# A change to a kernel

A Trainium2 kernel in raw Bass. Each change is traced through the code before it is run; then its result is given, and at the end why.

## The inputs

From the reference program:

~~~python
D_MODEL = 4096
BATCH = 1
SEQ = 256
DEPTH = 2
HEAD_DIM = 128
D_MIX = D_MODEL
BRANCH_WIDTH = D_MIX // 4
GLA_HEADS = BRANCH_WIDTH // HEAD_DIM
GLA_DK = HEAD_DIM // 2
GLA_DV = HEAD_DIM
GLA_RANK = 16
GLA_TAU = 16.0
GLA_CHUNK = 64
SWA_HEADS = BRANCH_WIDTH // HEAD_DIM
SWA_KV_HEADS = SWA_HEADS // 4
SWA_GROUP = SWA_HEADS // SWA_KV_HEADS
SWA_WINDOW = 128
DIFF_HEADS = BRANCH_WIDTH // HEAD_DIM
DIFF_DQK = HEAD_DIM // 2
DIFF_DV = HEAD_DIM
Q_BLOCK = 128
LRU_WIDTH = BRANCH_WIDTH
LRU_BLOCKS = BRANCH_WIDTH // HEAD_DIM
LRU_BLOCK_DIM = LRU_WIDTH // LRU_BLOCKS
LRU_C = 8.0
CONV_WIDTH = 4
NORM_EPS = 1e-6
IN_SPLITS = (
    GLA_HEADS * GLA_DK, GLA_HEADS * GLA_DK, GLA_HEADS * GLA_DV, GLA_RANK,
    SWA_HEADS * HEAD_DIM, SWA_KV_HEADS * HEAD_DIM, SWA_KV_HEADS * HEAD_DIM,
    DIFF_HEADS * 2 * DIFF_DQK, DIFF_HEADS * 2 * DIFF_DQK, DIFF_HEADS * DIFF_DV,
    LRU_WIDTH, D_MIX,
)
D_IN = sum(IN_SPLITS)
kernel_name = 'hybrid_parallel_heads_block'
~~~

The reference program's inputs, by name, type and shape:

~~~text
x: float32 [1, 256, 4096]
norm_w: float32 [2, 4096]
w_in: float32 [2, 4096, 11792]
w_out: float32 [2, 4096, 4096]
gla_w_up: float32 [2, 16, 512]
gla_b_up: float32 [2, 512]
gla_norm_w: float32 [2, 128]
swa_q_norm: float32 [2, 128]
swa_k_norm: float32 [2, 128]
swa_sinks: float32 [2, 8]
diff_q_norm: float32 [2, 64]
diff_k_norm: float32 [2, 64]
diff_lq1: float32 [2, 64]
diff_lk1: float32 [2, 64]
diff_lq2: float32 [2, 64]
diff_lk2: float32 [2, 64]
diff_out_norm: float32 [2, 128]
lru_conv_w: float32 [2, 4, 1024]
lru_conv_b: float32 [2, 1024]
lru_w_r: float32 [2, 8, 128, 128]
lru_b_r: float32 [2, 1024]
lru_w_i: float32 [2, 8, 128, 128]
lru_b_i: float32 [2, 1024]
lru_lambda: float32 [2, 1024]
~~~

## The kernel

This version passes the check below. Parts that the changes do not touch are left out, as marked.

~~~python
import math
from contextlib import ExitStack
import concourse.bass as bass
from concourse import mybir
F32 = mybir.dt.float32
F32R = mybir.dt.float32r
ALU = mybir.AluOpType
ACT = mybir.ActivationFunctionType
AX = mybir.AxisListType
P = 128
def hybrid_trunk(nc, x, norm_w, w_in, w_out, gla_w_up, gla_b_up, gla_norm_w,
                 swa_q_norm, swa_k_norm, swa_sinks, diff_q_norm, diff_k_norm,
                 diff_lq1, diff_lk1, diff_lq2, diff_lk2, diff_out_norm,
                 lru_conv_w, lru_conv_b, lru_w_r, lru_b_r, lru_w_i, lru_b_i, lru_lambda, out):
    DEPTH, D, D_IN = w_in.shape
    SEQ = x.shape[1]
    T = SEQ // P
    KT = D // P
    NC = 512
    KG = 2
    NG = KT // KG
    RING = 4
    RANK = gla_w_up.shape[1]
    BW = D // 4
    DK = 64
    HEADS = BW // P
# ... lines 27 to 44 left out
    Q_NORM, Q_LRU, Q_SQ, Q_SK, Q_DQ, Q_DK, Q_LAM, Q_YS, Q_SINK, Q_SLOPE, NQ = \
        0, 32, 104, 105, 106, 107, 108, 112, 144, 152, 160
    ctx = ExitStack()
    with ctx:
        def sb(name, shape, dt=F32):
            return ctx.enter_context(nc.sbuf_tensor(name, shape, dt))
        def sem(name):
            return ctx.enter_context(nc.semaphore(name))
        ahi = sb("act_hi", [P, KT, SEQ], F32R)
        alo = sb("act_lo", [P, KT, SEQ], F32R)
        F = sb("act_T", [P, KT * SEQ])
        Y = sb("mix_Y", [P, T, D])
# ... lines 57 to 60 left out
        wa_hi = sb("wa_hi", [P, KT, RANK], F32R)
        wa_lo = sb("wa_lo", [P, KT, RANK], F32R)
        ident = sb("ident", [P, P])
# ... lines 64 to 67 left out
        par = sb("par", [P, DEPTH, NQ])
        pc = sb("par_now", [P, NQ])
        rstd = sb("rstd", [P, T])
        ssq = sb("ssq", [P, T, 8])
        dist_swa = sb("dist_swa", [P, 3 * P])
        small = sb("small", [P, 64])
        cst = sb("cst", [P, 4])
        one, eps, tiny = cst[:, 0:1], cst[:, 1:2], cst[:, 2:3]
        MIX = sb("mix", [P, 4352])
# ... lines 77 to 82 left out
        def cut(base, size):
            return MIX[:, base:base + size]
        g_e, g_l1, g_g = cut(0, 256), cut(256, 256), cut(512, 256)
        g_eb, g_enb, g_es = cut(768, 256), cut(1024, 256), cut(1280, 256)
        g_qd, g_kd = cut(1536, 256), cut(1792, 256)
        g_ks = F[:, 4096:4608].rearrange("p (t c n) -> p t c n", t=T, c=2)
        g_q0, g_q1, g_kT = F[:, 4608:4864], F[:, 4864:5120], F[:, 5120:5376]
        g_S = F[:, 5376:5888].rearrange("p (k n) -> p k n", k=4)
        g_AT = F[:, 5888:6400]
# ... lines 92 to 98 stand in the diff
        s_qn, s_qT = cut(0, 256), cut(256, 256)
        s_s, s_p, s_pT = cut(512, 384), cut(896, 384), cut(1280, 384)
        s_sm = small[:, 0:16]
        s_sq = cut(1664, 256)
        l_x = cut(1920, 260)
        l_xc = cut(2180, 256)
        l_ri = cut(2436, 512)
# ... lines 106 to 120 left out
        x_old = cut(0, 1024).rearrange("p (t n) -> p t n", t=T)
        x_new = cut(1024, 1024).rearrange("p (t n) -> p t n", t=T)
        x_sq = cut(2048, 512)
        main = [ctx.enter_context(nc.psum_tensor(f"main{t}", [P, NC], F32)) for t in range(T)]
        M = [ctx.enter_context(nc.psum_tensor(f"mixer{k}", [P, NC], F32)) for k in range(6)]
        setup_in = sem("setup_in")
        consts = sem("consts")
        par_turned = sem("par_turned")
        par_copied = sem("par_copied")
        par_math = sem("par_math")
        par_act = sem("par_act")
        now_ready = sem("now_ready")
        w_landed = [sem(f"w_landed{s}") for s in range(RING // 2)]
        w_hi = sem("w_hi_ready")
        w_lo = sem("w_lo_ready")
        w_used = sem("w_used")
        a_hi = sem("act_hi_ready")
        a_lo = sem("act_lo_ready")
        main_ready = sem("main_ready")
        main_free = sem("main_free")
        pool_passed, pe_passed = sem("pool_passed"), sem("pe_passed")
        routed = sem("routed")
        wa_landed, wa_hi_s, wa_lo_s = sem("wa_landed"), sem("wa_hi_ready"), sem("wa_lo_ready")
# ... lines 144 to 152 stand in the diff
        L = {n: sem("lru_" + n) for n in
# ... lines 154 to 159 stand in the diff
        block = ctx.enter_context(nc.Block())
        def ds(i, n):
            return bass.ds(i, n)
        def no_hooks(g):
            pass
        @block.sync
        def _(sp):
            def weight_chunk(n, src):
                for g in range(NG):
                    sp.wait_ge(w_lo, n * NG + (g + 1))
                    sp.dma_start(raw[:, g % RING, :, :], src(g)).then_inc(w_landed[g % RING // 2], 16)
# ... lines 171 to 176 stand in the diff
                                          (9, 6, C_DIFF), (15, 8, C_GATE)):
                    with sp.Fori(0, count) as i:
                        weight_chunk(n0 + i + first, from_in(layer, i * NC + col))
                with sp.Fori(0, 8) as i:
                    weight_chunk(n0 + i + O0, lambda g: w_out[
                        layer, g * KG * P:(g + 1) * KG * P, ds(i * NC, NC)].rearrange(
                            "(k p) n -> p k n", p=P))
            sp.wait_ge(x_stored, 16 * 8 * (DEPTH + 1))
        @block.gpsimd
        def _(pool):
# ... lines 187 to 209 stand in the diff
            pool.memset(chunk1[:, :], 0.0).then_inc(consts, 1)
            pool.iota(dist[:, 0:P], pattern=[[-1, P]], base=0, channel_multiplier=1,
                      allow_small_or_imprecise_dtypes=True).then_inc(consts, 1)
            pool.iota(dist[:, P:3 * P], pattern=[[-1, 2 * P]], base=P, channel_multiplier=1,
                      allow_small_or_imprecise_dtypes=True).then_inc(consts, 1)
            pool.memset(par[:, :, Q_LAM + 1:Q_YS], 0.0)
            for h in range(HEADS):
                pool.memset(par[:, :, Q_SLOPE + h:Q_SLOPE + h + 1], -2.0 ** -(h + 1.0)).then_inc(consts, 1)
            pool.wait_ge(consts, 6 + HEADS)
            pool.affine_select(out=ident[:, :], in_=ident[:, :], compare_op=ALU.not_equal, fill=1.0,
                               base=0, pattern=[[-1, P]], channel_multiplier=1).then_inc(consts, 1)
            pool.affine_select(out=tri[:, :], in_=tri[:, :], compare_op=ALU.is_ge, fill=0.0,
                               base=0, pattern=[[1, P]], channel_multiplier=-1).then_inc(consts, 1)
            pool.affine_select(out=suf[:, :], in_=suf[:, :], compare_op=ALU.is_gt, fill=0.0,
                               base=0, pattern=[[-1, P]], channel_multiplier=1).then_inc(consts, 1)
            pool.affine_select(out=dist[:, 0:P], in_=dist[:, 0:P], compare_op=ALU.is_ge, fill=MASKED,
                               base=0, pattern=[[-1, P]], channel_multiplier=1).then_inc(consts, 1)
            pool.affine_select(out=dist[:, P:3 * P], in_=dist[:, P:3 * P], compare_op=ALU.is_ge,
                               fill=MASKED, base=P, pattern=[[-1, 2 * P]],
                               channel_multiplier=1).then_inc(consts, 1)
            pool.wait_ge(consts, 11 + HEADS)
            pool.memset(tri[0:DK, DK:P], 0.0).then_inc(consts, 1)
# ... lines 232 to 250 stand in the diff
            def hand_rx(layer, n):
                u = layer * 8 + n
                after(routed, layer * ROUTED + n + 9)
                after(L["turned"], u + 1)
                pool.tensor_copy(l_rx.rearrange("p (t n) -> p t n", t=T),
                                 Y[:, :, ds(n * P + 3 * BW, P)]).then_inc(L["rx"], 1)
            def mask_intra(layer, i):
                u = layer * 4 + i
                AT = g_AT.rearrange("p (u i) -> p u i", u=4)
                after(G["ATcopied"], u + 1)
                pool.affine_select(out=AT, in_=AT, compare_op=ALU.is_ge, fill=0.0, base=0,
                                   pattern=[[0, 4], [1, P]], channel_multiplier=-1).then_inc(G["ATmasked"], 1)
# ... lines 263 to 276 stand in the diff
                    mask_intra(layer, i)
                    route(layer, i + 4, Y[:, :, ds(i * NC + BW, NC)])
                mask_intra(layer, 2)
                route(layer, 6, skv)
                mask_intra(layer, 3)
                for first, dst in ((0, lambda i: Y[:, :, ds(i * NC + 3 * BW, NC)]),
# ... lines 283 to 285 left out
                    if first == 4:
                        after(G["y"], layer * 4 + 5)
                    with pool.Fori(0, 2) as i:
                        route(layer, i + 7 + first, dst(i))
                        hand_rx(layer, i + first)
                after(DF["y"], layer * 8 + 9)
# ... lines 292 to 298 stand in the diff
            def a_split_hi(s, g, first, scale, ready, base):
                act.wait_ge(ready, base)
                for k in range(KG * g, KG * g + KG):
                    ins = act.activation(ahi[:, k, :], F[:, k * SEQ:(k + 1) * SEQ], ACT.Copy,
                                         scale=pc[:, scale + k:scale + k + 1])
                ins.then_inc(a_hi, 1)
            def chunk(n, hooks=no_hooks, before=no_hooks):
                for g in range(NG):
                    before(g)
                    if g % 2 == 0:
                        act.wait_ge(w_landed[g % RING // 2], n * (32 * (NG // RING)) + 32 * (g // RING + 1))
                        act.wait_ge(w_used, n * NG + (g + 2))
                    act.activation(whi[:, g % RING, :, :], raw[:, g % RING, :, :], ACT.Copy).then_inc(w_hi, 1)
                    hooks(g)
            def evac(n, func):
                act.wait_ge(main_ready, n + 1)
                act.activation(stage[:, 0, :], main[0][:, :], func, scale=rstd[:, 0:1]).then_inc(main_free, 1)
                act.wait_ge(w_used, n * NG + (NG + RING))
                act.activation(stage[:, 1, :], main[1][:, :], func, scale=rstd[:, 1:2]).then_inc(main_free, 1)
# ... lines 318 to 323 left out
                evac(layer * CHUNKS + j + ROUTED, ACT.Silu)
                act.preload_act_table_set("natural_log_exp_and_others")
            def rsqrt(dst, src, n, ln, done, u):
                act.activation(dst, src, ACT.Ln, scale=1.0 / n, bias=eps[:, :]).then_inc(ln, 1)
                act.wait_ge(ln, u)
                act.activation(dst, dst, ACT.Exp, scale=-0.5).then_inc(done, 1)
# ... lines 330 to 336 stand in the diff
                    act.activation(g_l1, g_e, ACT.Ln, bias=one[:, :]).then_inc(G["l1"], 1)
                if g == 6:
                    act.wait_ge(G["sums"], u + 1)
                    act.activation(g_eb, M[1][:, 0:256], ACT.Exp)
                    act.activation(g_enb, M[1][:, 0:256], ACT.Exp, scale=-1.0)
                    act.activation(g_es, M[1][:, 256:512], ACT.Exp).then_inc(G["exps"], 1)
                    act.activation(g_dec, M[2][:, 0:4], ACT.Exp).then_inc(G["dec"], 1)
                if g == 10:
                    act.wait_ge(G["turned"], u + 1)
                    act.activation(g_q0[0:DK, :], M[3][0:DK, 0:256], ACT.Copy)
                    act.activation(g_q1[DK:P, :], M[3][DK:P, 0:256], ACT.Copy)
                    act.activation(g_kT, M[3][:, 256:512], ACT.Copy).then_inc(G["qkT"], 1)
                if g == 15:
                    act.wait_ge(G["o"], u + 1)
                    act.activation(g_sq, M[1][:, :], ACT.Square).then_inc(G["sq"], 1)
                    act.wait_ge(G["ssq"], u + 1)
                    rsqrt(g_rs[:, 4:8], g_rs[:, 0:4], P, G["ln"], G["rstd"], u + 1)
            def swa(u, g):
                if g == 1:
                    act.wait_ge(S["ssq"], u + 1)
                    rsqrt(s_sm[:, 2:4], s_sm[:, 0:2], P, S["ln"], S["rstd"], u + 1)
                if g == 7:
                    act.wait_ge(S["turned"], u + 1)
                    act.activation(s_qT, M[0][:, 0:256], ACT.Copy, scale=pc[:, Q_SQ:Q_SQ + 1]).then_inc(S["qT"], 1)
                if g == 10:
                    act.wait_ge(S["neg"], u + 1)
                    act.activation(s_p[:, 0:P], s_s[:, 0:P], ACT.Exp, bias=s_sm[:, 6:7],
                                   accum_out=s_sm[:, 8:9])
                    act.activation(s_p[:, P:3 * P], s_s[:, P:3 * P], ACT.Exp, bias=s_sm[:, 7:8],
                                   accum_out=s_sm[:, 9:10]).then_inc(S["p"], 1)
# ... lines 367 to 392 left out
            def diff(u, col, s):
# ... lines 394 to 396 left out
                if s == "turned":
                    act.wait_ge(DF["turned"], u + 1)
                    act.activation(d_q[0][0:DK, :], M[0][0:DK, 0:256], ACT.Copy, scale=pc[0:DK, Q_DQ:Q_DQ + 1])
                    act.activation(d_q[1][DK:P, :], M[0][DK:P, 0:256], ACT.Copy, scale=pc[DK:P, Q_DQ:Q_DQ + 1])
                    act.activation(d_kT, M[0][:, 256:512], ACT.Copy, scale=pc[:, Q_DK:Q_DK + 1]).then_inc(DF["qkT"], 1)
# ... lines 402 to 410 left out
                if s == "out":
                    act.wait_ge(DF["o"], u + 1)
                    for t in range(T):
                        ins = act.activation(d_osq[:, t * P:(t + 1) * P], M[4][:, t * P:(t + 1) * P], ACT.Square,
                                             accum_out=small[:, 26 + t:27 + t])
# ... lines 416 to 419 left out
                    for t in range(T):
                        ins = act.activation(Y[:, t, ds(col, P)], M[4][:, t * P:(t + 1) * P], ACT.Copy,
                                             scale=small[:, 28 + t:29 + t])
                    ins.then_inc(DF["y"], 1)
            def gate_out(layer, j, g, hooks=(8, 10)):
                if g in hooks:
                    half = hooks.index(g)
                    act.wait_ge(gate_T, layer * 16 + (j * 2 + half + 1))
                    act.activation(F[:, ds(j * 1024 + half * 512, 512)], M[5][:, :], ACT.Copy).then_inc(gate_F, 1)
            def square_x(f, i):
                act.wait_ge(x_added, f + 2)
                for t in range(T):
                    act.wait_ge(x_squared, f * T + (t + 1))
                    act.activation(x_sq, x_new[:, t, :], ACT.Square,
                                   accum_out=ssq[:, t, ds(i, 1)]).then_inc(x_squared, 1)
            def copy_x(f, i, half):
                act.wait_ge(x_T, f * 2 + half + 1)
                act.activation(F[:, ds(i * 1024 + half * 512, 512)], M[half][:, :], ACT.Copy).then_inc(x_F, 1)
            def finish_x(f, i):
                square_x(f, i)
                for half in range(2):
                    copy_x(f, i, half)
            act.preload_act_table_set("natural_log_exp_and_others")
            act.sem_inc(main_free, T)
# ... lines 444 to 459 stand in the diff
                    a_split_hi(layer * 2, g, 0, Q_NORM, x_F, layer * 16 + (g + 3))
                def split_y(g):
# ... lines 462 to 481 stand in the diff
                            evac_raw(layer, i + 3)
                        gla(layer * 4 + i, g)
                    chunk(n0 + i + B0, hooks_b)
                act.wait_ge(K["ssq"], layer + 1)
                rsqrt(s_sm[:, 4:8], s_sm[:, 0:4], P, K["ln"], K["rstd"], layer + 1)
                act.wait_ge(K["turned"], layer + 1)
                act.activation(kT_swa, M[0][:, :], ACT.Copy, scale=pc[:, Q_SK:Q_SK + 1]).then_inc(K["kT"], 1)
# ... lines 489 to 530 left out
        def _(dve):
            def a_split_lo(s, g, scale):
                dve.wait_ge(a_hi, s * NG + (g + 1))
                for k in range(KG * g, KG * g + KG):
                    ins = dve.scalar_tensor_tensor(
                        out=alo[:, k, :], in0=F[:, k * SEQ:(k + 1) * SEQ], scalar=pc[:, scale + k:scale + k + 1],
                        in1=ahi[:, k, :].bitcast(F32), op0=ALU.mult, op1=ALU.subtract)
                ins.then_inc(a_lo, 1)
            def chunk(n, hooks=no_hooks, before=no_hooks):
                for g in range(NG):
                    before(g)
                    dve.wait_ge(w_hi, n * NG + (g + 1))
                    dve.tensor_tensor(wlo[:, g % RING, :, :], raw[:, g % RING, :, :],
                                      whi[:, g % RING, :, :].bitcast(F32), ALU.subtract).then_inc(w_lo, 1)
                    hooks(g)
# ... lines 546 to 554 stand in the diff
                    q = gq[:, :, ds(i * P, P)]
                    k = gk[:, :, ds(i * P, P)]
                    v3 = lambda a: a.rearrange("p (t n) -> p t n", t=T)
                    dve.scalar_tensor_tensor(out=v3(g_qd), in0=q, scalar=DK ** -0.5, in1=v3(g_eb),
                                             op0=ALU.mult, op1=ALU.mult)
                    dve.tensor_tensor(v3(g_kd), k, v3(g_enb), ALU.mult).then_inc(G["qkd"], 1)
# ... lines 561 to 564 left out
                    ins.then_inc(G["kst"], 1)
                if g == 10:
                    dve.wait_ge(G["U"], u + 1)
                    dve.wait_ge(G["dec"], u + 1)
                    for c, (bank, off) in enumerate(((4, 0), (4, 256), (5, 0))):
                        if c:
                            dve.wait_ge(G["S"], u * 3 + c)
                        for h in range(2):
                            r = slice(h * DK, (h + 1) * DK)
                            src = M[bank][r, off + h * P:off + (h + 1) * P]
# ... lines 575 to 581 left out
                if g == 11:
                    dve.wait_ge(G["AT"], u + 1)
                    dve.tensor_copy(g_AT, M[0][:, :]).then_inc(G["ATcopied"], 1)
                if g == 15:
                    dve.wait_ge(G["sq"], u + 1)
                    dve.tensor_reduce(g_rs[:, 0:4], g_sq.rearrange("p (k n) -> p k n", k=4), AX.X,
                                      ALU.add).then_inc(G["ssq"], 1)
                    dve.wait_ge(G["rstd"], u + 1)
# ... lines 590 to 595 left out
            def swa(u, i, g):
                if g == 0:
                    dve.tensor_copy(s_sm[:, 14:16].unsqueeze(2), pc[:, Q_SINK:Q_SINK + 16].rearrange(
                        "p (q h) -> p q h", q=2)[:, :, ds(i, 1)]).then_inc(S["par"], 1)
                    q = Y[:, :, ds(i * P + BW, P)]
                    sq = s_sq.rearrange("p (t n) -> p t n", t=T)
                    dve.tensor_tensor(sq, q, q, ALU.mult).then_inc(S["sq"], 1)
                    dve.wait_ge(S["sq"], u + 1)
                    dve.tensor_reduce(s_sm[:, 0:2], sq, AX.X, ALU.add).then_inc(S["ssq"], 1)
# ... lines 605 to 667 left out
            def diff(u, head, s):
# ... lines 669 to 677 left out
                if s == "norm":
                    dve.wait_ge(DF["rstd"], u + 1)
# ... lines 680 to 686 left out
                if s == "scores":
                    dve.tensor_copy(d_sm[:, 28:29], pc[:, ds(head + Q_SLOPE, 1)]).then_inc(DF["par"], 1)
                    dve.wait_ge(DF["scores"], u + 1)
                    dve.wait_ge(DF["par"], u + 1)
# ... lines 691 to 701 left out
                if s == "w":
                    dve.wait_ge(DF["p"], u + 1)
                    dve.reciprocal(d_sm[:, 24:28], d_sm[:, 24:28]).then_inc(DF["rp"], 1)
# ... lines 705 to 716 left out
                    dve.scalar_tensor_tensor(out=d_w[:, P:384], in0=d_p[:, 512:768], scalar=d_sm[:, 27:28],
                                             in1=d_w[:, P:384], op0=ALU.mult, op1=ALU.add).then_inc(DF["w"], 1)
                if s == "wT":
                    dve.wait_ge(DF["wT"], u + 1)
                    dve.tensor_copy(d_wT, M[3][:, 0:384]).then_inc(DF["wTc"], 1)
            def gate_mult_y(layer, j):
                dve.wait_ge(main_free, (layer * CHUNKS + j + ROUTED + 2) * T)
                dve.tensor_tensor(stage[:, :, :], stage[:, :, :], Y[:, :, ds(j * NC, NC)],
# ... lines 725 to 731 stand in the diff
                dve.wait_ge(main_ready, n + 1)
                dve.tensor_tensor(x_new[:, 0, :], x_old[:, 0, :], main[0][:, :], ALU.add).then_inc(main_free, 1)
                dve.wait_ge(w_used, n * NG + (NG + RING))
                dve.tensor_tensor(x_new[:, 1, :], x_old[:, 1, :], main[1][:, :], ALU.add).then_inc(main_free, 1)
                dve.wait_ge(main_free, (n + 2) * T)
                dve.sem_inc(x_added, 1)
            def x_rms(layer1):
                dve.wait_ge(x_squared, layer1 * 16 + 1)
# ... lines 740 to 746 stand in the diff
            dve.wait_ge(setup_in, N_SETUP * 16)
            lq = cut(512, 512).rearrange("p (l q n) -> p l q n", l=2, q=4)
            for l in range(DEPTH):
                for s in range(2):
                    k = 2 * l + s
                    ins = dve.tensor_tensor_reduce(cut(1024 + k * DK, DK), lq[:, l, 2 * s, :],
# ... lines 753 to 782 left out
            dve.tensor_scalar(cut(1600, 16), lam, -1.0, None, ALU.mult).then_inc(par_copied, 1)
            dve.wait_ge(par_copied, 20)
            dve.tensor_tensor(cut(1600, 16), cut(1600, 16), lam, ALU.max).then_inc(par_math, 1)
            dve.wait_ge(par_act, 2)
# ... lines 787 to 805 left out
            link(dve.tensor_scalar(par[:, :, Q_LRU + 64:Q_LRU + 72], a2, -8.0, None, ALU.mult))
            for l in range(DEPTH):
                lam_init = 0.8 - 0.6 * math.exp(-0.3 * l)
                link(dve.tensor_scalar(small[:, 2 * l:2 * l + 1], small[:, 2 * l:2 * l + 1], lam_init, None, ALU.add))
                link(dve.tensor_tensor(par[:, l, Q_LAM:Q_LAM + 1], small[:, 2 * l + 1:2 * l + 2],
                                       small[:, 2 * l:2 * l + 1], ALU.subtract))
# ... lines 812 to 843 stand in the diff
                for t in range(T):
                    for h in range(2):
                        b = 2 * h + t
                        k = skv[:, t, h * P:(h + 1) * P]
                        ins = dve.tensor_tensor_reduce(cut(b * P, P), k, k, 1.0, 0.0, ALU.mult, ALU.add,
                                                       s_sm[:, b:b + 1])
                ins.then_inc(K["ssq"], 1)
                dve.wait_ge(K["rstd"], layer + 1)
# ... lines 852 to 882 left out
                chunk(n0 + O0, lambda g: gate_mult_y(layer, 7) if g == 2 else None,
                      before=lambda g: a_split_lo(layer * 2 + 1, g, Q_YS))
# ... lines 885 to 888 left out
        def _(pe):
            def mm(out_, lhsT, rhs, start, stop):
                return pe.matmul(out_, lhsT, rhs, start=start, stop=stop, skip_group_check=True)
            def chunk(n, s, hooks=no_hooks):
                for g in range(NG):
                    pe.wait_ge(w_lo, n * NG + (g + 1 + RING))
                    pe.wait_ge(a_lo, s * NG + (g + 2))
                    slot = g % RING
                    for t in range(T):
                        if g == 0:
                            pe.wait_ge(main_free, n * T + (t + 1))
                        tt = slice(t * P, (t + 1) * P)
                        for k in range(KG):
                            kt = KG * g + k
                            mm(main[t][:, :], ahi[:, kt, tt], whi[:, slot, k, :], kt == 0, False)
                            mm(main[t][:, :], ahi[:, kt, tt], wlo[:, slot, k, :], False, False)
                            ins = mm(main[t][:, :], alo[:, kt, tt], whi[:, slot, k, :], False, kt == KT - 1)
                        if g == NG - 1 and t == 0:
                            ins.then_inc(main_ready, 1)
                    ins.then_inc(w_used, 1)
                    hooks(g)
            def turn_x(f, halves=(0, 1)):
                for half in halves:
                    pe.wait_ge(x_F, f * 2 + (half + 1))
                    for k in range(2):
                        for t in range(T):
                            if half == 0 and k == 0 and t == 0:
                                pe.wait_ge(x_added, f + 2)
                            c = 2 * half + k
                            ins = pe.transpose(M[half][:, (2 * k + t) * P:(2 * k + t + 1) * P],
                                               x_new[:, t, c * P:(c + 1) * P], ident[:, :])
                    ins.then_inc(x_T, 1)
            def gla(u, i, g):
# ... lines 922 to 954 left out
                if g == 11:
# ... lines 956 to 963 left out
                    pe.wait_ge(G["ATmasked"], u * 2 + 2)
# ... lines 965 to 970 left out
            def swa(u, i, g):
                kv = (i // 4) * 256
                if g == 3:
# ... lines 974 to 976 left out
                    ins.then_inc(S["turned"], 1)
                if g == 5:
                    pe.wait_ge(S["qT"], u + 1)
                    mm(M[1][:, 0:P], s_qT[:, 0:P], kT_swa[:, ds(kv, P)], True, True)
                    mm(M[1][:, P:3 * P], s_qT[:, P:2 * P], kT_swa[:, ds(kv, 2 * P)], False, True).then_inc(S["scores"], 1)
# ... lines 982 to 986 left out
                if g == 11:
# ... lines 988 to 992 left out
                    mm(M[3][:, P:2 * P], s_pT[:, 2 * P:3 * P], skv[:, 1, ds(vc, P)], False, True).then_inc(S["o"], 1)
            def lru(layer, u, i, g):
                if g == 3:
                    pe.wait_ge(L["rx"], u + 1)
                    for t in range(T):
                        ins = pe.transpose(M[4][:, t * P:(t + 1) * P], l_rx[:, t * P:(t + 1) * P], ident[:, :])
                    ins.then_inc(L["turned"], 1)
                if g == 6:
                    pe.wait_ge(L["xc"], u + 1)
# ... lines 1002 to 1008 stand in the diff
                                           ident[:, :])
                    ins.then_inc(L["hT"], 1)
            def diff(u, hcol, s):
                if s == "turn":
                    pe.wait_ge(DF["qkn"], u + 1)
# ... lines 1014 to 1017 left out
                    ins.then_inc(DF["turned"], 1)
                if s == "scores":
                    pe.wait_ge(DF["qkT"], u + 1)
# ... lines 1021 to 1029 left out
                if s == "o":
# ... lines 1031 to 1034 left out
                    mm(M[4][:, P:2 * P], d_wT[:, 2 * P:3 * P], dv[:, 1, ds(hcol, P)], False, True).then_inc(DF["o"], 1)
            def turn_gated(layer, j, g, hooks=(4, 7)):
                if g in hooks:
# ... lines 1038 to 1040 left out
                    for k in range(2):
                        for t in range(T):
                            c = 2 * half + k
                            ins = pe.transpose(M[5][:, (2 * k + t) * P:(2 * k + t + 1) * P],
                                               stage[:, t, c * P:(c + 1) * P], ident[:, :])
                    ins.then_inc(gate_T, 1)
            pe.sem_inc(w_used, RING)
            pe.sem_inc(L["gates"], 1)
            pe.sem_inc(L["turned"], 1)
# ... lines 1050 to 1082 stand in the diff
                    chunk(n0 + i + B0, sx, lambda g: gla(layer * 4 + i, i, g))
                pe.wait_ge(K["kn"], layer + 1)
                for b in range(4):
                    ins = pe.transpose(M[0][:, b * P:(b + 1) * P], cut(b * P, P), ident[:, :])
                ins.then_inc(K["turned"], 1)
                pe.wait_ge(K["kT"], layer + 1)
                pe.sem_inc(pe_passed, 1)
# ... lines 1090 to 1126 left out
~~~

## The check

Each version is built for the chip and then run in the instruction-level simulator with its race detector on. The run must end, and the outputs must be finite and agree with the reference within bounds. A version can fail by a data race, a semaphore race, a deadlock, NaN or inf, wrong values, a read of memory that it has not written, or a refusal by the build. The simulator fills memory that was never written with NaN and refuses most reads of bytes that still belong to an earlier tile. The race detector takes semaphore waits and drains, with what follows from them, as order. Queue order serves between TensorE's matmuls and transposes, except in the row-tile case below; on another engine it does not order a compute instruction's write after an earlier compute instruction's read, whatever the distance. It also counts as data races, when nothing orders them, two engines on one PSUM bank and 32-partition quadrant, reads included; two matmuls from different row tiles of one tiling mode into one bank and quadrant; and two Pool instructions in which different Q7 cores both read or both write the same 16 partitions, the cores being counted from each operand's start partition. A wait on an engine's compute instruction covers its earlier compute instructions. Most reads of SBUF or PSUM bytes last written under another tensor's name are refused, padding included.

## Change 1, to the kernel above

~~~diff
--- before.py
+++ after.py
@@ -92,7 +92,7 @@
         g_dec = F[:, 6400:6404]
         g_rs = F[:, 6404:6412]
         g_sq = cut(2048, 512)
-        g_a = cut(2560, T * RANK).rearrange("p (t n) -> p t n", t=T)
+        inv_rms = cut(2560, T * (RANK + 1)).rearrange("p (t n) -> p t n", t=T)
         g_aT = MIX[0:RANK + 1, 2688:2944]
         g_wup = MIX[0:RANK + 1, 3072:3584]
         wa_raw = cut(3584, KT * RANK).rearrange("p (k n) -> p k n", k=KT)
@@ -144,9 +144,10 @@
         gate_mult = sem("gate_mult")
         gate_T, gate_F = sem("gate_turned"), sem("gate_copied")
         gla_zero, lru_zero, diff_zero = sem("gla_zero"), sem("lru_zero"), sem("diff_zero")
-        a_sum, a_ready, a_T, a_up = sem("a_summed"), sem("a_ready"), sem("a_turned"), sem("a_up")
+        a_sum, a_ready, a_up = sem("a_summed"), sem("a_ready"), sem("a_up")
+        inv_zero, inv_ready = sem("inv_zero"), sem("inv_ready")
         G = {n: sem("gla_" + n) for n in
-             "logit e l1 g sums exps dec qkd kst turned U qkT S AT ATcopied ATmasked o sq ssq ln rstd y".split()}
+             "logit e l1 min g sums exps dec qkd kst turned U qkT S AT ATcopied ATmasked o sq ssq ln rstd y".split()}
         S = {n: sem("swa_" + n) for n in
              "par sq ssq ln rstd qn turned qT scores s max neg p sink den rden pT pTc o y".split()}
         K = {n: sem("swak_" + n) for n in "ssq ln rstd kn turned kT".split()}
@@ -154,6 +155,8 @@
              "par rx w_landed turned x c0 c1 c2 xc gates r i t a ln2 ln1 d ix sf u h hT y".split()}
         DF = {n: sem("diff_" + n) for n in
               "par ssq sqk ln rstd qkn turned qkT scores s max neg p rp coef w0 w wT wTc o osq oln orstd y".split()}
+        x_in = [sem(f"x_in{i}") for i in range(4)]
+        sq_act, sq_dve = sem("sq_act"), sem("sq_dve")
         x_loaded, x_added, x_stored = sem("x_loaded"), sem("x_added"), sem("x_stored")
         x_squared, x_T, x_F = sem("x_squared"), sem("x_turned"), sem("x_copied")
         rs_sum, rs_ln, rs_ready = sem("rs_sum"), sem("rs_ln"), sem("rs_ready")
@@ -171,6 +174,10 @@
             def from_in(layer, col):
                 return lambda g: w_in[layer, g * KG * P:(g + 1) * KG * P, ds(col, NC)].rearrange(
                     "(k p) n -> p k n", p=P)
+            for i in range(4):
+                cols = slice(i * BW, (i + 1) * BW)
+                sp.dma_start(Y[:, :, cols], x[0, :, cols].rearrange("(t p) n -> p t n", p=P)
+                             ).then_inc(x_in[i], 16)
             with sp.Fori(0, DEPTH) as layer:
                 n0 = layer * CHUNKS
                 for first, count, col in ((0, 4, C_GLA), (4, 3, C_SWA), (7, 2, C_RX),
@@ -187,23 +194,6 @@
             def after(semaphore, value):
                 pool.wait_ge(semaphore, value)
                 pool.sem_inc(pool_passed, 1)
-            r1, r2 = MIX[:, 0:128], MIX[0:76, 128:256]
-            row = 0
-            def rows(dst, src):
-                pool.dma_start(dst, src).then_inc(setup_in, 16)
-            rows(r1[0:64, :], norm_w.rearrange("l (k p) -> (l k) p", p=P))
-            rows(r1[64:128, :], lru_conv_w.rearrange("l w (n p) -> (l w n) p", p=P))
-            for q, src in enumerate((lru_conv_b, lru_b_r, lru_b_i, lru_lambda)):
-                rows(r2[16 * q:16 * q + 16, :], src.rearrange("l (n p) -> (l n) p", p=P))
-            for q, src in enumerate((gla_norm_w, swa_q_norm, swa_k_norm, diff_out_norm)):
-                rows(r2[64 + 2 * q:66 + 2 * q, :], src)
-            for q, src in enumerate((diff_q_norm, diff_k_norm)):
-                for c in range(2):
-                    rows(r2[72 + 2 * q:74 + 2 * q, c * DK:(c + 1) * DK], src)
-            for l in range(DEPTH):
-                rows(par[:, l, Q_SINK:Q_SINK + HEADS], swa_sinks[l, :].partition_broadcast(P))
-                for q, src in enumerate((diff_lq1, diff_lk1, diff_lq2, diff_lk2)):
-                    rows(cut(512 + (4 * l + q) * DK, DK), src[l, :].partition_broadcast(P))
             pool.memset(ident[:, :], 0.0).then_inc(consts, 1)
             pool.memset(tri[:, :], 1.0 / TAU).then_inc(consts, 1)
             pool.memset(suf[:, :], 1.0 / TAU).then_inc(consts, 1)
@@ -232,19 +222,20 @@
             pool.memset(suf[DK:P, 0:DK], 0.0).then_inc(consts, 1)
             for c in range(2):
                 pool.memset(chunk1[c * DK:(c + 1) * DK, c:c + 1], 1.0 / TAU).then_inc(consts, 1)
-            def load_x(f, src, i):
+            def load_x(f, i):
                 after(x_added, f + 1)
-                pool.dma_start(x_old, src[0, :, ds(i * NC, NC)].rearrange("(t p) n -> p t n", p=P)
+                pool.dma_start(x_old, out[0, :, ds(i * NC, NC)].rearrange("(t p) n -> p t n", p=P)
                                ).then_inc(x_loaded, 16)
             def store_x(f, i):
                 after(x_added, f + 2)
                 pool.dma_start(out[0, :, ds(i * NC, NC)].rearrange("(t p) n -> p t n", p=P), x_new
                                ).then_inc(x_stored, 16)
             pool.sem_inc(routed, 1)
-            pool.wait_ge(par_act, 2)
+            for i in range(4):
+                pool.wait_ge(x_in[i], 16)
             with pool.Fori(0, 8) as i:
-                load_x(i, x, i)
-                store_x(i, i)
+                pool.dma_start(out[0, :, ds(i * NC, NC)].rearrange("(t p) n -> p t n", p=P),
+                               Y[:, :, ds(i * NC, NC)]).then_inc(x_stored, 16)
             def route(layer, j, dst):
                 after(main_free, (layer * CHUNKS + j + 2) * T)
                 pool.tensor_copy(dst, stage[:, :, :]).then_inc(routed, 1)
@@ -263,14 +254,15 @@
                 after(G["ATmasked"], u * 2 + 1)
                 pool.memset(AT[0:DK, :, DK:P], 0.0).then_inc(G["ATmasked"], 1)
             with pool.Fori(0, DEPTH) as layer:
-                after(a_lo, layer * 2 * NG + (NG + 1))
                 pool.dma_start(g_wup[0:RANK, :], gla_w_up[layer, :, :]).then_inc(a_up, 16)
                 pool.dma_start(g_wup[RANK:RANK + 1, :],
                                gla_b_up[ds(layer, 1), :]).then_inc(a_up, 16)
                 pool.dma_start(wa_raw, w_in[layer, :, C_A:C_A + RANK].rearrange(
                     "(k p) n -> p k n", p=P)).then_inc(wa_landed, 16)
+                after(a_lo, layer * 2 * NG + (NG + 1))
                 route(layer, 0, gq)
                 route(layer, 1, gk)
+                after(x_stored, layer * 128 + 128)
                 with pool.Fori(0, 2) as i:
                     route(layer, i + 2, Y[:, :, ds(i * NC, NC)])
                 with pool.Fori(0, 2) as i:
@@ -292,7 +284,7 @@
                 with pool.Fori(0, 8) as i:
                     f = layer * 8 + i + 8
                     after(x_stored, layer * 128 + i * 16 + 16)
-                    load_x(f, out, i)
+                    load_x(f, i)
                     store_x(f, i)
         @block.scalar
         def _(act):
@@ -330,7 +322,10 @@
             def gla(u, g):
                 if g == 4:
                     act.wait_ge(G["logit"], u + 1)
-                    act.activation(g_e, M[0][:, 0:256], ACT.Abs).then_inc(G["e"], 1)
+                    for t in range(T):
+                        ins = act.activation(g_e[:, t * P:(t + 1) * P], M[0][:, t * P:(t + 1) * P], ACT.Abs,
+                                             scale=rstd[:, t:t + 1])
+                    ins.then_inc(G["e"], 1)
                     act.wait_ge(G["e"], u * 2 + 1)
                     act.activation(g_e, g_e, ACT.Exp, scale=-1.0).then_inc(G["e"], 1)
                     act.wait_ge(G["e"], u * 2 + 2)
@@ -444,16 +439,43 @@
             act.sem_inc(gate_F, 1)
             act.sem_inc(x_squared, 1)
             act.sem_inc(DF["y"], 1)
+            r1, r2 = MIX[:, 0:128], MIX[0:76, 128:256]
+            row = 0
+            def rows(dst, src):
+                act.dma_start(dst, src).then_inc(setup_in, 16)
+            rows(r1[0:64, :], norm_w.rearrange("l (k p) -> (l k) p", p=P))
+            rows(r1[64:128, :], lru_conv_w.rearrange("l w (n p) -> (l w n) p", p=P))
+            for q, src in enumerate((lru_conv_b, lru_b_r, lru_b_i, lru_lambda)):
+                rows(r2[16 * q:16 * q + 16, :], src.rearrange("l (n p) -> (l n) p", p=P))
+            for q, src in enumerate((gla_norm_w, swa_q_norm, swa_k_norm, diff_out_norm)):
+                rows(r2[64 + 2 * q:66 + 2 * q, :], src)
+            for q, src in enumerate((diff_q_norm, diff_k_norm)):
+                for c in range(2):
+                    rows(r2[72 + 2 * q:74 + 2 * q, c * DK:(c + 1) * DK], src)
+            for l in range(DEPTH):
+                rows(par[:, l, Q_SINK:Q_SINK + HEADS], swa_sinks[l, :].partition_broadcast(P))
+                for q, src in enumerate((diff_lq1, diff_lk1, diff_lq2, diff_lk2)):
+                    rows(cut(512 + (4 * l + q) * DK, DK), src[l, :].partition_broadcast(P))
+            def copy_input(q):
+                act.wait_ge(x_T, q + 1)
+                act.activation(F[:, q * NC:(q + 1) * NC], M[2 + q % 4][:, :], ACT.Copy).then_inc(x_F, 1)
+            for q in range(NG // 2):
+                copy_input(q)
             act.wait_ge(par_math, 5)
             act.activation(small[:, 0:4], small[:, 0:4], ACT.Exp).then_inc(par_act, 1)
             act.wait_ge(par_math, 6)
             act.activation(cut(1600, 16), cut(1600, 16), ACT.Exp, scale=-1.0).then_inc(par_act, 1)
-            with act.Fori(0, 8) as i:
-                finish_x(i, i)
+            for q in range(NG // 2, NG):
+                copy_input(q)
+            for i in range(8):
+                if i:
+                    act.wait_ge(sq_act, i)
+                ins = act.activation(x_sq, Y[:, 0, i * NC:(i + 1) * NC], ACT.Square,
+                                     accum_out=ssq[:, 0, i:i + 1]).then_inc(sq_act, 1)
+            act.wait_ge(sq_act, 8)
+            act.sem_inc(x_squared, 8)
             with act.Fori(0, DEPTH) as layer:
                 n0 = layer * CHUNKS
-                act.wait_ge(rs_sum, layer + 1)
-                rsqrt(rstd[:, :], small[:, 30:32], D, rs_ln, rs_ready, layer + 1)
                 act.wait_ge(now_ready, layer + 1)
                 act.wait_ge(w_used, n0 * NG + RING)
                 def split_x(g):
@@ -462,20 +484,20 @@
                     if g == 0:
                         act.wait_ge(w_used, n0 * NG + O0 * NG + RING)
                     a_split_hi(layer * 2 + 1, g, 0, Q_YS, gate_F, layer * 16 + (g + 2))
-                chunk(n0, before=split_x)
+                def hooks_first(g):
+                    if g == 5:
+                        act.wait_ge(rs_sum, layer + 1)
+                        rsqrt(rstd[:, :], small[:, 30:32], D, rs_ln, rs_ready, layer + 1)
+                    if g == 7:
+                        act.wait_ge(wa_landed, layer * 16 + 16)
+                        act.activation(wa_hi[:, :, :], wa_raw, ACT.Copy).then_inc(wa_hi_s, 1)
+                chunk(n0, hooks_first, before=split_x)
                 with act.Fori(0, 3) as i:
                     chunk(n0 + i + 1, lambda g: evac_raw(layer, i) if g == 1 else None)
                 act.wait_ge(x_stored, layer * 128 + 128)
-                act.wait_ge(wa_landed, layer * 16 + 16)
-                act.activation(wa_hi[:, :, :], wa_raw, ACT.Copy).then_inc(wa_hi_s, 1)
                 act.wait_ge(a_sum, layer + 1)
-                for t in range(T):
-                    ins = act.activation(g_a[:, t, :], M[0][:, t * RANK:(t + 1) * RANK], ACT.Copy,
-                                         scale=rstd[:, t:t + 1])
-                ins.then_inc(a_ready, 1)
+                act.activation(g_aT, M[1][0:RANK + 1, 0:256], ACT.Copy).then_inc(a_ready, 1)
                 act.wait_ge(gla_zero, layer + 1)
-                act.wait_ge(a_T, layer + 1)
-                act.activation(g_aT[0:RANK, :], M[1][0:RANK, 0:256], ACT.Copy).then_inc(a_ready, 1)
                 with act.Fori(0, 4) as i:
                     def hooks_b(g):
                         if g == 1:
@@ -546,9 +568,14 @@
             def gla(layer, u, i, g):
                 vcol = i * 2 * P
                 if g == 4:
+                    dve.wait_ge(G["logit"], u + 1)
+                    for t in range(T):
+                        ins = dve.tensor_scalar(g_g[:, t * P:(t + 1) * P], M[0][:, t * P:(t + 1) * P], 0.0,
+                                                rstd[:, t:t + 1], ALU.min, ALU.mult)
+                    ins.then_inc(G["min"], 1)
+                    dve.wait_ge(G["min"], u + 1)
                     dve.wait_ge(G["l1"], u + 1)
-                    dve.scalar_tensor_tensor(out=g_g, in0=M[0][:, 0:256], scalar=0.0, in1=g_l1,
-                                             op0=ALU.min, op1=ALU.subtract).then_inc(G["g"], 1)
+                    dve.tensor_tensor(g_g, g_g, g_l1, ALU.subtract).then_inc(G["g"], 1)
                 if g == 6:
                     dve.wait_ge(G["exps"], u + 1)
                     dve.wait_ge(routed, layer * ROUTED + 5)
@@ -725,7 +752,7 @@
                                   ALU.mult).then_inc(gate_mult, 1)
             def add_x(layer, i):
                 f = layer * 8 + i + 8
-                dve.wait_ge(x_loaded, f * 16 + 16)
+                dve.wait_ge(x_loaded, (layer * 8 + i) * 16 + 16)
                 dve.wait_ge(x_stored, f * 16)
                 dve.wait_ge(x_F, f * 2 + 2)
                 n = layer * CHUNKS + i + O0
@@ -740,7 +767,7 @@
                 dve.tensor_reduce(small[:, 30:32], ssq[:, :, :], AX.X, ALU.add).then_inc(rs_sum, 1)
             dve.sem_inc(w_lo, RING)
             dve.sem_inc(a_lo, 1)
-            dve.sem_inc(x_added, 1)
+            dve.sem_inc(x_added, 9)
             dve.memset(one, 1.0).then_inc(par_math, 1)
             dve.memset(eps, EPS).then_inc(par_math, 1)
             dve.memset(tiny, 1e-19).then_inc(par_math, 1)
@@ -812,32 +839,40 @@
             dve.wait_ge(consts, 15 + HEADS)
             link(dve.tensor_scalar(dist_swa[:, :], dist[:, :], float(P), MASKED, ALU.is_ge, ALU.mult))
             link(dve.tensor_tensor(dist_swa[:, :], dist_swa[:, :], dist[:, :], ALU.max))
-            dve.wait_ge(x_loaded, 16)
-            dve.tensor_copy(x_new, x_old).then_inc(x_added, 1)
-            with dve.Fori(1, 8) as i:
-                dve.wait_ge(x_loaded, i * 16 + 16)
-                dve.wait_ge(x_F, i * 2 + 2)
-                dve.wait_ge(x_stored, i * 16)
-                dve.tensor_copy(x_new, x_old).then_inc(x_added, 1)
+            for i in range(8):
+                dve.wait_ge(x_in[i // 2], 16)
+                if i:
+                    dve.wait_ge(sq_dve, i)
+                dve.tensor_tensor_reduce(cut(2560, NC), Y[:, 1, i * NC:(i + 1) * NC], Y[:, 1, i * NC:(i + 1) * NC],
+                                         1.0, 0.0, ALU.mult, ALU.add, ssq[:, 1, i:i + 1]).then_inc(sq_dve, 1)
+            dve.wait_ge(sq_dve, 8)
+            dve.sem_inc(x_squared, 8)
             with dve.Fori(0, DEPTH) as layer:
                 n0 = layer * CHUNKS
                 dve.wait_ge(a_lo, layer * 2 * NG + 1)
                 dve.tensor_copy(pc[:, :], par[:, ds(layer, 1), :].rearrange("p a n -> p (a n)")
                                 ).then_inc(now_ready, 1)
-                x_rms(layer + 1)
                 dve.wait_ge(now_ready, layer + 1)
                 dve.wait_ge(w_used, n0 * NG + RING)
-                chunk(n0, before=lambda g: a_split_lo(layer * 2, g, Q_NORM))
+                def hooks_first(g):
+                    if g == 4:
+                        x_rms(layer + 1)
+                        dve.memset(inv_rms[:, :, :], 0.0).then_inc(inv_zero, 1)
+                    if g == 8:
+                        dve.wait_ge(wa_hi_s, layer + 1)
+                        dve.tensor_tensor(wa_lo[:, :, :], wa_raw, wa_hi[:, :, :].bitcast(F32),
+                                          ALU.subtract).then_inc(wa_lo_s, 1)
+                    if g == 10:
+                        dve.wait_ge(rs_ready, layer + 1)
+                        dve.wait_ge(inv_zero, layer + 1)
+                        dve.reciprocal(inv_rms[:, :, RANK:RANK + 1], rstd[:, :].unsqueeze(2)).then_inc(inv_ready, 1)
+                chunk(n0, hooks_first, before=lambda g: a_split_lo(layer * 2, g, Q_NORM))
                 with dve.Fori(0, 3) as i:
                     chunk(n0 + i + 1)
-                dve.wait_ge(wa_hi_s, layer + 1)
-                dve.tensor_tensor(wa_lo[:, :, :], wa_raw, wa_hi[:, :, :].bitcast(F32),
-                                  ALU.subtract).then_inc(wa_lo_s, 1)
                 dve.memset(g_ks, 0.0)
                 dve.memset(g_q0, 0.0)
                 dve.memset(g_q1, 0.0)
-                dve.memset(g_S[:, 0, :], 0.0)
-                dve.memset(g_aT, 1.0).then_inc(gla_zero, 1)
+                dve.memset(g_S[:, 0, :], 0.0).then_inc(gla_zero, 1)
                 with dve.Fori(0, 4) as i:
                     chunk(n0 + i + B0, lambda g: gla(layer, layer * 4 + i, i, g))
                 dve.wait_ge(routed, layer * ROUTED + 8)
@@ -1002,7 +1037,7 @@
                     pe.wait_ge(L["w_landed"], u * 32 + 32)
                     mm(M[5][:, 0:256], l_w[:, 0, :], l_xc, True, True)
                     mm(M[5][:, 256:512], l_w[:, 1, :], l_xc, False, True).then_inc(L["gates"], 1)
-                if g == 11:
+                if g == 12:
                     pe.wait_ge(L["h"], u + 1)
                     for t in range(T):
                         ins = pe.transpose(M[4][:, 256 + t * P:256 + (t + 1) * P], l_h[:, t * P:(t + 1) * P],
@@ -1050,33 +1085,44 @@
             pe.sem_inc(G["y"], 1)
             pe.sem_inc(S["y"], 1)
             pe.sem_inc(x_F, 2)
+            def turn_input(q):
+                pe.wait_ge(x_in[q // 4], 16)
+                if q >= 4:
+                    pe.wait_ge(x_F, q - 1)
+                for k in range(2):
+                    for t in range(T):
+                        c = 2 * q + k
+                        ins = pe.transpose(M[2 + q % 4][:, (2 * k + t) * P:(2 * k + t + 1) * P],
+                                           Y[:, t, c * P:(c + 1) * P], ident[:, :])
+                ins.then_inc(x_T, 1)
+            pe.wait_ge(consts, 15 + HEADS)
+            for q in range(NG // 2):
+                turn_input(q)
             pe.wait_ge(setup_in, N_SETUP * 16)
-            pe.wait_ge(consts, 15 + HEADS)
             pe.transpose(M[0][:, 0:P], MIX[:, 0:P], ident[:, :])
             pe.transpose(M[1][:, 0:76], MIX[0:76, P:2 * P], ident[0:76, 0:76]).then_inc(par_turned, 1)
+            for q in range(NG // 2, NG):
+                turn_input(q)
             pe.wait_ge(par_copied, 18)
-            with pe.Fori(0, 8) as i:
-                turn_x(i)
             with pe.Fori(0, DEPTH) as layer:
                 n0 = layer * CHUNKS
                 sx, sy = layer * 2, layer * 2 + 1
-                with pe.Fori(0, 4) as i:
-                    chunk(n0 + i, sx)
+                chunk(n0, sx)
+                pe.wait_ge(inv_ready, layer + 1)
+                pe.wait_ge(x_F, layer * 16 + 18)
+                for t in range(T):
+                    mm(M[1][0:RANK + 1, t * P:(t + 1) * P], inv_rms[:, t, :], ident[:, :], t == 0, True)
                 pe.wait_ge(wa_lo_s, layer + 1)
-                for t in range(T):
-                    tt = slice(t * P, (t + 1) * P)
-                    for k in range(KT):
-                        o = M[0][:, t * RANK:(t + 1) * RANK]
-                        mm(o, ahi[:, k, tt], wa_hi[:, k, :], k == 0, False)
-                        mm(o, ahi[:, k, tt], wa_lo[:, k, :], False, False)
-                        ins = mm(o, alo[:, k, tt], wa_hi[:, k, :], False, k == KT - 1)
+                for k in range(KT):
+                    o = M[1][0:RANK, 0:SEQ]
+                    mm(o, wa_hi[:, k, :], ahi[:, k, :], False, False)
+                    mm(o, wa_lo[:, k, :], ahi[:, k, :], False, False)
+                    ins = mm(o, wa_hi[:, k, :], alo[:, k, :], False, k == KT - 1)
                 ins.then_inc(a_sum, 1)
-                pe.wait_ge(a_ready, layer * 2 + 1)
+                with pe.Fori(0, 3) as i:
+                    chunk(n0 + i + 1, sx)
+                pe.wait_ge(a_ready, layer + 1)
                 pe.wait_ge(gla_zero, layer + 1)
-                for t in range(T):
-                    ins = pe.transpose(M[1][0:RANK, t * P:(t + 1) * P], g_a[:, t, :], ident[:, :])
-                ins.then_inc(a_T, 1)
-                pe.wait_ge(a_ready, layer * 2 + 2)
                 pe.wait_ge(a_up, layer * 32 + 32)
                 pe.sem_inc(pe_passed, 1)
                 with pe.Fori(0, 4) as i:
~~~

### Trace

1. Hunks in order.
- `g_a` becomes `inv_rms`, MIX 2560:2594, shape [P, 2, 17].
- Semaphores: `a_T` goes; `inv_zero`, `inv_ready`, `G["min"]`, `x_in[0..3]`, `sq_act`, `sq_dve` come.
- SP loads x into `Y` in four column blocks, one `x_in[i]` each.
- Setup `rows` DMAs move from Pool to ACT.
- `load_x` always reads `out`; Pool stores `Y` to `out` on `x_stored`.
- Pool layer loop: `g_wup` and `wa_raw` DMAs move above `after(a_lo, ...)`; `after(x_stored, ...)` is added.
- ACT `gla` g==4: Abs of `M[0]` scaled by `rstd`.
- ACT setup: `copy_input` from `M[2..5]` to `F`; squares of `Y[:, 0]` through `x_sq`.
- ACT `hooks_first`: rsqrt at g==5, `wa_hi` at g==7; `g_aT` copied from `M[1]`.
- DVE `gla` g==4: the `M[0]` read now waits on `G["logit"]` and precedes the `G["l1"]` wait.
- `add_x` count on `x_loaded`; `x_added` starts at 9.
- DVE squares of `Y[:, 1]` through `cut(2560, NC)`; DVE `hooks_first`; `g_aT` memset removed.
- PE: lru hook 11 becomes 12; `turn_input`; matmuls into `M[1][0:17]`.

2. Counts. `x_squared`: 1 + 8 + 8 = 17, and `x_rms(1)` waits 16 + 1 = 17. `x_added`: formerly 1 + 8 = 9, now preset to 9; `load_x(8, 0)` waits 9. `x_F`: 2 + 16 = 18; `split_x` waits g + 3, from 3 to 18. `x_T` reaches 16; `copy_x(8, ., 0)` waits 17. `x_loaded`: no setup loads remain, and `add_x(0, 0)` waits 16, `add_x(1, 7)` waits 256 = 16 loads. `x_stored`: eight setup stores give 128. All agree with the waits.

3. `turn_input` and `copy_input`. Trip q uses bank `M[2 + q % 4]` and columns 256q to 256q + 255, block q // 4, matching `x_in[q // 4]`. Is a bank reused too early? At q = 4 PE waits `x_F >= 3`, which is 2 plus copy 0, the last reader of `M[2]`. At q = 15 it waits 14, twelve copies, so copy 11 of `M[5]` is done. Deadlock? ACT does copies 0 to 7, then waits `par_math`; PE needs only `x_F >= 10` up to q = 11 and issues the parameter transposes after q = 7, so DVE can progress. No cycle shows.

4. Setup stores on `x_stored`. Eight DMAs are in flight on one semaphore. Could a partial count be waited on? The waits for i * 16 in the DVE setup loop are removed. Remaining waits before new stores are for 128, or 16 + 16i when all 128 have long been waited. The Trainium skill, "DMA: Bandwidth & Descriptors", says only a full count means landed data; 128 is the full count.

5. Scratch in MIX during setup. `x_sq` is 2048:2560 and DVE's scratch 2560:3072. Pool's hoisted DMAs write `g_wup` at 3072:3584 and `wa_raw` at 3584:4096 (32 × 16 = 512). These are disjoint, and from the printed parameter regions (0:1280, 1600:1616). At layer 1 Pool has passed `after(x_added, ...)` for the last chunk, which follows the end of layer 0's mixers on DVE. `memset(inv_rms)` follows `dve.wait_ge(sq_dve, 8)`. At layer 1 it overwrites `l_ri` bytes (2436:2948) after `x_rms(2)`, which waits for the last squares of layer 0. Closed by those waits.

6. `Y` overwritten by routes. `route(layer, 2)` follows `after(x_stored, 128)` for the stores, and `main_free` for chunk 2. That evacuation uses `rstd`, which follows `rs_sum` and `x_squared >= 17`, so both square loops are done. PE's transposes precede chunk 0 in its queue and complete before `main_ready`. Closed through `main_free`.

7. The `M[1]` group. Matmul t = 0 has start set and writes partitions 0:17, columns 0:128. By the Trainium skill, "PSUM — Partial Sum Buffer", this clears the bits of the bank in quadrant 0; t = 1 finds clear bits and overwrites columns 128:256. The rank matmuls then add onto zeros in rows 0:16, and row 16 holds 1/rstd. The logit is then raw·W + b/rstd, and scaling by `rstd` restores the normalised value; min(x, 0)·rstd is right since rstd > 0. Earlier readers of `M[1]`: `par_copied >= 18` at layer 0, `x_F >= 34` at layer 1. ACT reads after `a_sum`; PE waits `a_ready`, now one increment per layer. The stationary float32r operands with 16 columns and a 16-partition output are new; the Trainium skill gives no rule for that size, so a build refusal stays a minor open risk.

8. `rstd` timing. ACT g==5 waits `rs_sum`, raised at DVE g==4, which needs `w_hi` up to slot 4 only. DVE g==10 waits `rs_ready`. The first `evac` comes later on ACT, in chunk 1; `evac_raw` is left out. In `evac`, `main_ready` needs DVE's `w_lo` for g = 15, after the `rs_ready` wait at g==10, so the `rstd` read is ordered.

9. `gla` g==4, bank `M[0]`. In the passing code DVE read `M[0][:, 0:256]` after `dve.wait_ge(G["l1"], u + 1)`, which covers ACT's earlier Abs of `M[0]`. Now ACT runs `act.wait_ge(G["logit"], u + 1)` then reads `M[0][:, t*P:(t+1)*P]`, and DVE runs `dve.wait_ge(G["logit"], u + 1)` then `tensor_scalar` on the same slices. Does anything else order them? Before its g==4 hook DVE waited `w_hi >= n*16 + 5`, raised by ACT's weight copy for g = 4. That copy comes before `hooks(g)` on ACT, so it does not cover the Abs. The `G["l1"]` wait now sits after DVE's read. In the other direction, ACT waits on nothing from DVE's g==4 hook: `G["min"]` is waited only by DVE, and `w_used >= n*16 + 6` derives from `w_lo` for g ≤ 1. So for u = 0, and every u to 7, two engines read bank `M[0]` on all four quadrants unordered. The Trainium skill, "PSUM — Partial Sum Buffer", lists ScalarE read against VectorE read of one bank and quadrant as a collision, and the check counts reads. This is a data race.

10. lru hook moved to g==12. The transposes still wait `L["h"]`; the consumers of `L["hT"]` are left out, so a cycle cannot be tested here. It lies after the GLA phase in any case.

11. Weighing. Counts, bank rotation and the PSUM group close on printed waits. The unordered pair of reads of `M[0]` in step 9 follows from the semaphores alone, so it holds on every schedule, and it is met in the first GLA chunk of layer 0. The float32r operand shape in step 7 is only a possibility, though it would come earlier. The forecast is a PSUM bank race between ACT and DVE.

Verdict before the run: it fails with a data race (chance of passing: 5 in 100).

### Result

The version failed with a data race.

~~~text
PsumBankConflict: PSUM bank conflict (core 0): DVE READ(mixer0) and the earlier Activation READ(mixer0) both use PSUM bank 2, partitions 0-31, and nothing orders them: the earlier instruction is Activation instruction #165 and engine DVE is only synchronized with Activation instructions through #163.
Prior Instruction I-1811 : ACT Activation out=[dt.float32@mix_set+128:[[4352, 128], [1, 128]]] in=[dt.float32@mixer0_set+128:[[512, 128], [1, 128]], 0, dt.float32@rstd_set+1:[[2, 128], [1, 1]], 0] func=ActivationFunctionType.Abs  update:S[gla_e]++1
Current Instruction I-3140 : DVE TensorScalarPtr wait:S[gla_logit]>=R[DVE_tmp_3137] out=[dt.float32@mix_set+512:[[4352, 128], [1, 128]]] in=[dt.float32@mixer0_set:[[512, 128], [1, 128]], 0, dt.float32@rstd_set:[[2, 128], [1, 1]]] op0=AluOpType.min reverse0=False op1=AluOpType.mult reverse1=False apply_transpose=False is_tensor_scalar_addr=False is_scalar_tensor_tensor=False is_tensor_tensor_scan=False negate_second_output=False 
~~~

## Trying a fix

Step 9 found this fault: DVE I-3140 is the `ALU.min` `tensor_scalar` on `mixer0`, held only by `gla_logit`; Activation I-1811 is the second `ACT.Abs`, number 165, beyond the covered 163. The repair puts that read after the Abs: its own `G["e"]` count does so.

~~~diff
--- before.py
+++ after.py
@@ -569,5 +569,5 @@
                 vcol = i * 2 * P
                 if g == 4:
-                    dve.wait_ge(G["logit"], u + 1)
+                    dve.wait_ge(G["e"], u * 2 + 1)
                     for t in range(T):
                         ins = dve.tensor_scalar(g_g[:, t * P:(t + 1) * P], M[0][:, t * P:(t + 1) * P], 0.0,
~~~

The second Abs raises `G["e"]` to `u * 2 + 1`, covers the first Abs, and itself follows `G["logit"]`, so DVE gets both orders. The later Exp increment follows ACT's own wait on that count, so it does not race. ACT needs nothing from this DVE hook before raising it, so no cycle arises. What remains is code the first fault hid: the lru hook at g == 12, whose `hT` consumers are left out, and the layer 1 reuse of buffers. Passing is likely. Chance of passing: 83 in 100.

The patched version passed the check.

The run confirms the new order, DVE's `ALU.min` read after both Abs reads, in the simulator; the patched version was not run on a chip. The patch cures the fault and gives up only the overlap of that read with the Abs; it need not wait for Exp or Ln. Other orders would serve too: `dve.wait_ge(G["l1"], u + 1)` put back ahead of the read, or a wait of ACT on `G["min"]` ahead of the Abs. No run tested the `g == 12` hunk alone, so its need is not proven.

## Why change 1 failed

The deciding rule comes from the check: two engines on one PSUM bank and 32-partition quadrant need an order, reads included and even on disjoint columns. Before the change, `dve.wait_ge(G["l1"], u + 1)` stood ahead of DVE's read and covered the Abs. On a chip the reads could collide: the Trainium skill, "PSUM — Partial Sum Buffer", reports error status 1004 and wrong data for such overlapping reads (not run on a chip here).

The trace in hindsight. The forecast was right, and step 9 decided it: it names the two engines, the displaced `G["l1"]` wait, and why `w_hi` does not cover the Abs. Step 7's doubt about the 16-column float32r stationary operands is settled for the build, since the version ran and the patched version passed with those lines. Step 10's open cycle rested on left-out consumers of `L["hT"]`; the patched version keeps `g == 12` and ends. Steps 3, 5, 6 and 8 leaned partly on left-out lines (some of the `par_math` increments, the unprinted parameter regions, `evac_raw`); the passing run shows no fault there in the simulator.

To carry over. When a change moves an engine's PSUM access above a wait or gives it a new wait, check every access that another engine makes to the same bank and quadrant, reads included; the two need an order that follows from waits or drains, directly or through other engines, even on disjoint columns.
